# A change to a kernel

A Trainium2 kernel in raw Bass. Each change is traced through the code before it is run; then its result is given, and at the end why.

## The inputs

From the reference program:

~~~python
D_MODEL = 1024
BATCH = 1
SEQ = 512
DEPTH = 1
GRID_W = 64
CTX_LEN = 256
D_A = D_MODEL
HEAD_A = 64
H_A = D_A // HEAD_A
R_W = 64
R_A = 64
R_G = 128
SHIFT_W = 3
GN_EPS = 64e-5
D_B = D_MODEL
CHUNK = 128
G_B = 8
C_B = D_B // G_B
N_EXP = 16
CAP_FACTOR = 2
D_FF = 2 * D_MODEL
N_RWKV = 3 * D_A + 2 * R_W + 2 * R_A + R_G
N_IN = N_RWKV + 2 * D_B + 2 * D_MODEL
ALPHA = (2 * DEPTH) ** 0.25
BETA = (8 * DEPTH) ** -0.25
LN_EPS = 1e-5
_first_inputs = first_inputs
_narrow_inputs = first_inputs
DEPTH_2 = 2
N_EVEN = (DEPTH_2 + 1) // 2
N_ODD = DEPTH_2 // 2
EPS = 1e-6
DA_HEADS = 4
DA_HEAD_DIM = 64
DA_WIDTH = DA_HEADS * 2 * DA_HEAD_DIM
Q_BLOCK = 128
T5_BUCKETS = 32
T5_MAX_DIST = 128
LRU_WIDTH = D_MODEL // 2
LRU_BLOCKS = 8
LRU_BLOCK = LRU_WIDTH // LRU_BLOCKS
CONV_W = 4
CONV_PAD = (2, 1)
LRU_C = 8.0
EVEN_IN = 4 * DA_WIDTH + 2 * LRU_WIDTH
EVEN_MIX = DA_WIDTH + LRU_WIDTH
NA_HEADS = 16
NA_HEAD_DIM = 64
NA_WIDTH = NA_HEADS * NA_HEAD_DIM
NA_WIN_R = 8
NA_WIN_C = 16
def setup_inputs(seed=0):
    out = dict(first_inputs(seed))
    for name, value in second_inputs(seed + 1).items():
        if name != "x":
            out[name + "_2"] = value
    return out
def setup_inputs(seed=0):
    import zlib
    import numpy as np
    out = dict(_drawn_inputs(seed))
    spreads = {}
    factors = {'ada_b_2': 6.959,
     'norm_g_2': 8.0,
     'final_g_2': 8.519,
     't5_table_2': 8.0,
     'da_lam_2': 8.0,
     'da_subln_g_2': 8.0,
     'lru_conv_b_2': 8.0,
     'lru_w_a_2': 3.358,
     'lru_b_a_2': 47.69,
     'lru_b_x_2': 8.0,
     'na_rpb_2': 8.0}
    for name, (base, spread) in spreads.items():
        noise = np.random.default_rng([zlib.crc32(name.encode()), seed]).standard_normal(out[name].shape)
        drawn = base * np.exp(spread * noise) if base else spread * noise
        out[name] = __import__('jax').numpy.asarray(drawn.astype(out[name].dtype))
    for name, factor in factors.items():
        out[name] = (out[name] * factor).astype(out[name].dtype)
    return out
~~~

## The kernel

This version passes the check below. Parts that the changes do not touch are left out, as marked.

~~~python
from contextlib import ExitStack
import concourse.bass as bass
import numpy as np
from concourse import mybir
F32 = mybir.dt.float32
ALU = mybir.AluOpType
ACT = mybir.ActivationFunctionType
AX = mybir.AxisListType
P = 128
T, TC, D = 512, 256, 1024
TA = T + TC
KT = D // P
# ... lines 13 to 34 left out
        self.bank = [stack.enter_context(nc.psum_tensor(f"bank{i}", [P, 512], F32)) for i in range(8)]
# ... lines 36 to 51 left out
def start_at_one(nc, sems):
    with nc.Block() as block:
        @block.sync
        def _(sp):
            for sem in sems.values():
# ... lines 57 to 104 left out
class Conditioning:
# ... lines 106 to 110 left out
        self.row = k.sb(name + "_row", [P, 2, self.W], s)
# ... lines 112 to 139 left out
    def move_row(self, act, i):
# ... lines 141 to 143 left out
        act.activation(self.row[:, i % 2, :], self.k.bank[self.row_banks[i % 2]][:], ACT.Copy).then_inc(self.row_moved, 1)
    def add_bias(self, dve, chunks, at, bias):
        per = self.W // P
# ... lines 147 to 154 left out
        per = self.W // P
        self.out = bank[:, 0:per * len(chunks)]
        self.w = k.sb("ws_w", [P, 2, KT // 2, self.W], s)
        self.sums = k.sb("ws_sums", [P, self.SUMS, self.W], s)
# ... lines 159 to 192 left out
        per = self.W // P
# ... lines 194 to 200 left out
        per, which = self.W // P, self.chunks[chunks[0]][2]
# ... lines 202 to 205 left out
def stage_modulated_norm(k, hT, w_low, low_loaded, masks):
# ... lines 207 to 209 left out
    S = {n: k.sem("n1_" + n) for n in names}
    own_d, own_p = k.sem("n1_dve"), k.sem("n1_pool")
    with ExitStack() as s, nc.Block() as block:
# ... lines 213 to 222 left out
        sc = k.sb("sc", [P, KT, 3], s)
# ... lines 224 to 245 left out
        def _(act):
# ... lines 247 to 253 left out
            for j in range(KT):
                act.wait_ge(S["turned"], 2 * j + 2)
                act.wait_ge(S["scaled"], 1)
                act.activation(hT[:, j, T:TA], k.bank[2 + 2 * (j % 2)][:, 0:TC], ACT.Identity,
                               scale=sc[:, j, 1:2], bias=k.mod[:, j, 1:2]).then_inc(S["moved_c"], 1)
# ... lines 259 to 312 left out
    mm, shift_done = (k.sem("lr_" + x) for x in "mm shift_done".split())
# ... lines 314 to 347 left out
STEPS = TA // HEAD
CTX_STEPS = TC // HEAD
LEVELS = 5
MASK_COPIES = 5
def scan_masks(k, s):
    return dict(
        cum=k.sb("m_cum", [P, 2, 2, P], s),
        part=k.sb("m_part", [P, 2, 2, 2, HEAD], s),
# ... lines 356 to 378 left out
    def keep(view, base, pattern, mult, fill=0.0, op=ALU.is_ge):
# ... lines 380 to 385 left out
        for part in range(2):
# ... lines 387 to 403 left out
def copy_scan_masks(sp, m):
    lower, upper = slice(0, HEAD), slice(HEAD, P)
    sp.wait_ge(m["made"], 1)
    sp.dma_start(m["part"][upper], m["part"][lower]).then_inc(m["copied"], 16)
# ... lines 408 to 413 left out
class Scratch:
# ... lines 415 to 418 left out
    def take(self, pe, *what):
        n, R = len(self.nth), len(self.banks)
        self.nth[what] = n
        if n >= R:
            pe.wait_ge(self.moved[n % R], n // R)
        return self.banks[n % R]
    def fill(self, last, *what):
        last.then_inc(self.filled[self.nth[what] % len(self.banks)], 1)
# ... lines 427 to 432 left out
    def settled(self, eng, *what):
        n, R = self.nth[what], len(self.banks)
        eng.wait_ge(self.moved[n % R], n // R + 1)
def stage_scan(k, hT, th, da, sg, ya, spare, m, first_chunk, first_loaded):
    nc, A = k.nc, k.A
    bank = k.bank
# ... lines 439 to 442 left out
    S = {n: k.sem("scan_" + n) for n in names}
    own_d, own_p = k.sem("scan_dve"), k.sem("scan_pool")
    H = [slice(HEAD * h, HEAD * h + HEAD) for h in range(2)]
    O = H[::-1]
    XS, CS = slice(TC, TA), slice(0, TC)
    SEGMENTS = (CS, XS)
    GROUPS = STEPS // 4
    with ExitStack() as s:
# ... lines 451 to 464 left out
        bt = k.sb("bt", [P, 2, TA], s)
        kt = k.sb("kt", [P, 2, TA], s)
        sig = k.sb("sig", [P, 2, TA // P, P], s)
        qr = k.sb("qr", [P, 2, 2, 2, TA], s)
# ... lines 469 to 472 left out
        px = k.sb("px", [P, STEPS - CTX_STEPS, 2, 2, 2, HEAD], s)
        pc = k.sb("pc", [P, CTX_STEPS, 2, 2, HEAD], s)
        X = k.sb("X", [P, 2, 8, HEAD], s)
        XT = k.sb("XT", [P, GROUPS, 8, HEAD], s)
        pm = k.sb("pm", [P, 8, HEAD], s)
        tokK = k.sb("tokK", [P, STEPS, 2, HEAD], s)
        Z = k.sb("Z", [P, 2, 2, HEAD], s)
# ... lines 480 to 484 left out
        tokV = per_step(flat[:, 0:2 * TA])
        tokB = per_step(flat[:, 2 * TA:4 * TA])
        sqj = flat[:, 4 * TA:5 * TA]
        U = flat[:, 5 * TA:5 * TA + P].rearrange("p (d c) -> p d c", d=2)
        rn = flat[:, 5 * TA + P:5 * TA + 2 * P].rearrange("p (d c) -> p d c", d=2)
        ZG = k.sb("ZG", [P, 2, HEAD], s)[:]
        Y, RU, INV, INVT, PROJ = (bank[i] for i in range(5))
        DZ = RU[:, 2 * P:3 * P]
        sc = Scratch(k, "scratch", bank[5:8])
        block = s.enter_context(nc.Block())
        w_rkv = A["w_in"][0, :, 0:3 * D].rearrange("(i p) (s n c) -> p i s n c", p=P, s=3, n=KT)
        taps = A["shift_conv"][0, :, 0:3 * D].rearrange("w (s n c) -> n w s c", s=3, n=KT)
        vec = lambda name: A[name].rearrange("l (n c) -> n l c", c=P)
        r_k = A["r_k"][0].rearrange("(n h) c -> n (h c)", h=2)
# ... lines 499 to 503 left out
        live = lambda j: 0 <= j < KT
        cs = lambda n: slice(HEAD * n, HEAD * n + HEAD)
        TURNS = range(-1, KT + 1)
        level_no = lambda j, g, l: (j * GROUPS + g) * LEVELS + l + 1
        step_no = lambda j, n: j * STEPS + n + 1
        z_no = lambda j, n: j * (STEPS - 1) + n + 1
        z_scaled_no = lambda j, n: j * (STEPS - 2) + n
        y_no = lambda j, n: j * (STEPS - CTX_STEPS) + n - CTX_STEPS + 1
        K_X, K_V, R_X, V_X = range(4)
# ... lines 513 to 521 left out
        def part(n, d, l, i):
            if n < CTX_STEPS:
                return pc[:, n, d, l, :]
            return px[:, n - CTX_STEPS, d, l, i, :]
        @block.tensor
        def _(pe):
# ... lines 528 to 556 left out
            def project(j, which, piece):
                if not live(j):
                    return
                if piece == 0:
# ... lines 561 to 566 left out
                    if proj_no(j, which) > 1:
                        pe.wait_ge(S["shift"], shift_no(j, which - 1) if which else shift_no(j - 1, V_X))
# ... lines 569 to 588 left out
            def spread_inverse(j):
# ... lines 590 to 592 left out
                for i in range(2):
# ... lines 594 to 596 left out
                    sc.fill(last, "inverse", j, i)
            def cumulate(j, t):
# ... lines 599 to 604 left out
                o = sc.take(pe, "cum", j, t)
                for d in range(2):
                    if t < NC_:
                        tile = NX + t if d == 0 else NT - 1 - t
                    else:
                        tile = t - NC_ if d == 0 else NT - 1 - t
# ... lines 611 to 639 stand in the diff
                elif name == "B":
                    pe.wait_ge(S["be_done"], 2 * j + (g > 0) + 1)
                else:
                    pe.wait_ge(S["ke_done"], 2 * j + (g > 0) + 1)
                return sc.take(pe, "tok" + name, j, g)
            def turn_tokens(o, name, g, q):
                n, d = 4 * g + q // 2, q % 2
                src = (vjr if d else vj)[:, cs(n)] if name == "V" else (bt if name == "B" else kt)[:, d, cs(n)]
                for h in H:
                    last = mm(o[h, cs(q)], src[h], m["id64"][h], start=True, stop=True)
# ... lines 650 to 657 left out
            def multiply(j, g, q):
                for h, c in zip(H, O):
                    last = mm(INV[c, cs(q)], part(4 * g + q // 2, q % 2, 0, 0)[h], X[h, (j * GROUPS + g) % 2, q, :], start=True, stop=True)
                return last
            def product_ready(j, g, l):
                if l == 0:
                    sc.settled(pe, "x0", j, g)
                if level_no(j, g, l) > 1:
                    pe.wait_ge(S["x_done"], level_no(j, g, l) - 1)
            def product(j, g, l, sj, before, n):
                inverse, values, keys = live(j), live(sj) and before is not None and before >= CTX_STEPS, n is not None and n < STEPS - 1 and live(sj)
                if inverse:
                    product_ready(j, g, l)
                if values:
                    values_ready(sj, before)
                for q in range(8):
                    if inverse:
# ... lines 675 to 696 stand in the diff
                if live(j):
                    pe.wait_ge(S["mask"], level_no(j, g, LEVELS - 1))
                if live(tj):
                    pe.wait_ge(S["xt0_done"], tj * GROUPS + tg + 1)
                    o = sc.take(pe, "x0", tj, tg)
                for q in range(8):
                    if live(j):
                        for c in O:
                            last = mm(INVT[c, q * HEAD // 2:(q + 1) * HEAD // 2], pm[c, q, :], XT[c, g, q, HEAD // 2:HEAD], start=True, stop=True)
                    if live(tj):
                        for h, c in zip(H, O):
                            turned = mm(o[h, cs(q)], XT[c, tg, q, :], m["id64"][c], start=True, stop=True)
                if live(j):
                    last.then_inc(S["corr"], 1)
                if live(tj):
                    sc.fill(turned, "x0", tj, tg)
            def correct(j, g, l):
                if not live(j):
                    return
                pe.wait_ge(S["mask"], level_no(j, g, l))
                b, w = 2 << l, HEAD // 2
                into = lambda bank, half, q: bank[half, q * w:q * w + w].rearrange("p (n i) -> p n i", i=b)
                for q in range(8):
                    for h, c in zip(H, O):
                        mm(into(INV, h, q), XT[c, g, q, :], blocks(pm[c, q, :], b, 0), start=True, stop=True)
# ... lines 722 to 751 stand in the diff
                pe.wait_ge(S["r_neg"], step_no(j, n))
                if n % 4 == 0:
                    pe.wait_ge(S["x_done"], level_no(j, n // 4, LEVELS - 1))
                for d in range(2):
                    for h, c in zip(H, O):
                        last = mm(RU[h, cs(2 + d)], XT[c, n // 4, n % 4 * 2 + d, :], rn[c, d, :], start=False, stop=True, skip_group_check=True)
                last.then_inc(S["u_mm"], 1)
            def carry_ready(j, n):
                if n or j:
                    pe.wait_ge(S["z_done"], z_no(j, n) - 1)
                if n % 4 == 0:
                    sc.settled(pe, "tokK", j, n // 4)
                    sc.settled(pe, "tokV", j, n // 4)
            def carry(j, n, d):
                for h in H:
                    mm(DZ[h, cs(d)], tokK[h, n, d, :], tokV[h, n, d, :], start=(d == 0), stop=False, skip_group_check=True)
            def read_out(j, n):
# ... lines 769 to 773 left out
                if n < STEPS - 1:
                    for d in range(2):
                        for h in H:
# ... lines 777 to 781 left out
            def read_values(j, n, d, i):
                t = (STEPS - 1 - n) if d else n - CTX_STEPS
                left, right = ((Z[:, n % 2, d, :], qr[:, j % 2, 1, d, cs(n)]),
                               (tokV[:, n, d, :], part(n, d, 1, 1)),
                               (U[:, d, :], part(n, d, 0, 1)))[i]
                for h in H:
                    last = mm(Y[h, cs(t)], left[h], right[h], start=(n == CTX_STEPS and d == 0 and i == 0), stop=(i == 2), skip_group_check=True)
                return last
# ... lines 790 to 809 left out
            def spread_rstd(j):
                if not live(j):
                    return
                pe.wait_ge(S["rstd_wide"], j + 1)
                o = sc.take(pe, "rstd", j)
                for t in range(NX):
                    last = mm(o[:, t * P:t * P + P], ysq[:, t * P:t * P + P], k.ident[:], start=True, stop=True)
                sc.fill(last, "rstd", j)
            def gate(j):
                if live(j):
                    pe.wait_ge(S["g_loaded"], 16 * (j + 1))
                    o = sc.take(pe, "gate", j)
                    sc.fill(mm(o[:], g2j[:], sg[:], start=True, stop=True), "gate", j)
            def beside(j, at):
# ... lines 824 to 826 left out
                if at == (0, 0, 1):
                    project(b, K_X, 0)
                if at == (0, 1, 0):
                    project(b, K_X, 1)
# ... lines 831 to 844 stand in the diff
                    rates(b, 2)
                    to_tokens(j, "B", 0)
                if at == (0, 4, 0):
                    to_tokens(j, "K", 0)
                    decays(b, 0)
                if at == (0, 4, 1):
                    center(a)
                    decays(b, 1)
                    decays(b, 2)
# ... lines 854 to 872 stand in the diff
                if at == (1, 3, 1):
                    project(b, R_X, 1)
                if at == (1, 4, 1):
                    project(b, R_X, 2)
# ... lines 877 to 887 left out
                if at == (2, 2, 1):
                    scores(b, 0)
                    scores(b, 2)
# ... lines 891 to 900 left out
            BESIDE = {(0, 0): ("V", 0), (1, 0): ("V", 1), (1, 1): ("B", 1), (1, 2): ("K", 1), (1, 3): ("V", 2), (1, 4): ("B", 2),
                      (2, 0): ("K", 2)}
            for j in TURNS:
                for s in range(3):
                    sj, n = steps_of(j, s)
# ... lines 906 to 919 stand in the diff
                            solve(sj, n + l)
                            correct(j, s, l)
                            read_out(sj, n + l)
# ... lines 923 to 926 left out
        def _(sp):
# ... lines 928 to 954 left out
            for b in range(1, KT + 1):
# ... lines 956 to 965 left out
                if live(b):
                    sp.wait_ge(S["proj"], proj_no(b - 1, K_V))
# ... lines 968 to 977 left out
        def _(act):
            f = act.activation
            col = lambda j, c: pcol[:, j % 3, c:c + 1]
# ... lines 981 to 989 stand in the diff
                    f(U, RU[:, P:2 * P].rearrange("p (d v) -> p d v", d=2), ACT.Copy).then_inc(S["u_done"], 1)
            def rate(j, i):
                if not live(j):
                    return
                o = sc.read(act, "rate", j, i)
                if i == 0:
                    act.wait_ge(S["par_done"], j + 1)
                    if j:
                        act.wait_ge(S["be_done"], 2 * j)
                if i == 0:
                    last = f(ra[:, 0, XS], o[:], ACT.Sigmoid, bias=col(j, 14))
                elif i == 1:
# ... lines 1002 to 1040 left out
            def square(j):
                if live(j):
                    act.wait_ge(S["shift"], shift_no(j, K_V))
                    f(sqj, kj[:], ACT.Square, scale=col(j, 9)).then_inc(S["sq_done"], 1)
# ... lines 1045 to 1048 left out
            def widen(j):
                if live(j):
                    act.wait_ge(S["ss_inv"], j + 1)
                    f(sqj.rearrange("p (n c) -> p n c", c=HEAD), length[:].rearrange("p t h -> p (t h)").unsqueeze(2).to_broadcast([P, 2 * NT, HEAD]),
                      ACT.Copy).then_inc(S["inverse_wide"], 1)
            def blend(j):
                if live(j):
# ... lines 1056 to 1058 left out
                    f(kt[:], ra[:], ACT.Identity, scale=col(j, 10), bias=col(j, 16)).then_inc(S["t1_done"], 1)
# ... lines 1060 to 1069 left out
            def copy_y(j):
                if live(j):
                    act.wait_ge(S["y_mm"], y_no(j, STEPS - 1))
                    if j:
                        sc.settled(act, "gate", j - 1)
                    f(yj[:], Y[:], ACT.Copy).then_inc(S["y_copied"], 1)
# ... lines 1076 to 1088 left out
            def beside(j, at):
# ... lines 1090 to 1110 left out
                    deviation(a)
                if at == (1, 0, 1):
                    widen_rstd(a)
                if at == (1, 1, 0):
# ... lines 1115 to 1125 stand in the diff
                if at == (1, 4, 1):
                    x0(j, 2)
                    widen(b)
                if at == (2, 0, 0):
# ... lines 1130 to 1146 left out
            def widen_rstd(j):
                if live(j):
                    act.wait_ge(S["rstd_done"], j + 1)
                    f(ysq[:].rearrange("p (n c) -> p n c", c=HEAD), rstd[:].unsqueeze(2).to_broadcast([P, 2 * NX, HEAD]),
                      ACT.Copy).then_inc(S["rstd_wide"], 1)
            for j in TURNS:
                for s in range(3):
                    sj, n = steps_of(j, s)
# ... lines 1155 to 1162 left out
        def _(pool):
# ... lines 1164 to 1166 left out
            def xt0(j, g):
                if not live(j):
                    return
                pool.wait_ge(S["part_moved"], j * GROUPS + g + 1)
# ... lines 1171 to 1173 left out
                pool.wait_ge(own_p, j * GROUPS + g + 1)
                tt(o, o, wide(m["id64"][:]), ALU.add).then_inc(S["xt0_done"], 1)
            def new_k(j):
# ... lines 1177 to 1179 left out
                pool.wait_ge(S["shift"], shift_no(j, K_V))
                tt(kt[:, 0, :], kt[:, 0, :], kj[:], ALU.mult)
                tt(kt[:, 1, CS], kt[:, 1, CS], kj[:, CS][:, ::-1], ALU.mult)
                tt(kt[:, 1, XS], kt[:, 1, XS], kj[:, XS][:, ::-1], ALU.mult).then_inc(S["kf_done"], 1)
            def scaled_k(j, seg):
# ... lines 1185 to 1190 left out
                tt(kt[:, :, c], kt[:, :, c], bt[:, :, c], ALU.mult).then_inc(S["ke_done"], 1)
            def r_times_k(j):
                if not live(j):
                    return
                pool.wait_ge(S["rr_done"], j + 1)
                pool.wait_ge(S["ke_done"], 2 * j + 2)
# ... lines 1197 to 1201 left out
                tt(rkr[:, j % 2, :], qr[:, j % 2, 1, 0, XS], kt[:, 0, XS], ALU.mult).then_inc(S["rk_done"], 1)
            def reverse_v(j, seg):
                if not live(j):
                    return
                pool.wait_ge(S["shift"], shift_no(j, (K_V, V_X)[seg]))
# ... lines 1207 to 1221 left out
        def _(dve):
# ... lines 1223 to 1225 left out
            def mask(j, g, l):
                if live(j):
                    dve.wait_ge(S["prod"], level_no(j, g, l))
                    tt(pm[:], INV[:].rearrange("p (q t) -> p q t", q=8), m["level"][:, l, :].unsqueeze(1).to_broadcast([P, 8, HEAD]),
                       ALU.mult).then_inc(S["mask"], 1)
            def update(j, g, l):
                if not live(j):
                    return
                dve.wait_ge(S["corr"], level_no(j, g, l))
# ... lines 1235 to 1240 left out
                tt(x, x, z(INVT), ALU.subtract).then_inc(S["x_done"], 1)
            def state(j, n):
                if live(j) and n < STEPS - 1:
                    scale = lambda n: g2[:, j % 2, :, n:n + 1].to_broadcast([P, 2, HEAD])
                    new = Z[:, (n + 1) % 2]
                    dve.wait_ge(S["z_mm"], z_no(j, n))
                    if n == 0:
                        dve.wait_ge(S["g2_done"], j + 1)
                        tt(new, DZ.rearrange("p (d v) -> p d v", d=2), scale(n), ALU.mult).then_inc(S["z_done"], 1)
# ... lines 1250 to 1254 left out
                    if n + 1 < STEPS - 1:
                        dve.wait_ge(S["z_done"], z_no(j, n))
                        tt(ZG, new, scale(n + 1), ALU.mult).then_inc(S["z_scaled"], 1)
# ... lines 1258 to 1263 left out
            def shift(j, which):
                if not live(j):
                    return
                dve.wait_ge(S["proj"], proj_no(j, which))
                mine = Steps(dve, S["shift"], shift_no(j, which - 1) if which else SHIFTED * j)
                taps_of = lambda i: [col(j, 3 * t + i) for t in range(3)]
                if which == K_X:
                    if j:
                        dve.wait_ge(S["ke_done"], 2 * j)
                    shifted(mine, dve, [(kj[:, XS], PROJ[:], T)], taps_of(1))
                elif which == K_V:
                    if j:
                        sc.settled(dve, "tokV", j - 1, 0)
                    parts_ = ((kj[:, CS], PROJ[:, 0:TC], taps_of(1)), (vj[:, CS], PROJ[:, TC:2 * TC], taps_of(2)))
                    for dst, z, w in parts_:
                        mine.then(ts(dst, z, w[1], None, ALU.mult))
                    mine.settle()
                    for dst, z, w in parts_:
                        mine.then(stt(dst[:, 1:TC], z[:, 0:TC - 1], w[0], dst[:, 1:TC], ALU.mult, ALU.add))
                    mine.settle()
                    for dst, z, w in parts_:
                        mine.then(stt(dst[:, 0:TC - 1], z[:, 1:TC], w[2], dst[:, 0:TC - 1], ALU.mult, ALU.add))
                    mine.settle()
                elif which == R_X:
                    shifted(mine, dve, [(rj[:], PROJ[:], T)], taps_of(0))
                else:
                    if j:
                        sc.settled(dve, "tokV", j - 1, 1)
                        sc.settled(dve, "tokV", j - 1, 2)
                    shifted(mine, dve, [(vj[:, XS], PROJ[:], T)], taps_of(2))
# ... lines 1294 to 1297 left out
            def parts(j, n):
                if not live(j):
                    return
                z = sc.read(dve, "score", j, n)
                if n >= CTX_STEPS:
                    if j:
                        dve.wait_ge(S["y_mm"], y_no(j - 1, n))
                    last = tt(px[:, n - CTX_STEPS].rearrange("p d l i t -> p (d l i t)"), z[:],
                              m["part"][:].rearrange("p d l i t -> p (d l i t)"), ALU.mult)
                else:
                    if j:
                        dve.wait_ge(S["z_mm"], z_no(j - 1, n + 1))
                    for i in range(2):
                        last = tt(pc[:, n + i], z[:, 4 * HEAD * i:4 * HEAD * (i + 1)].rearrange("p (d l t) -> p d l t", d=2, l=2),
                                  m["part"][:, :, :, 0, :], ALU.mult)
                sc.free(last, "score", j, n)
# ... lines 1314 to 1337 left out
            def scaled_b(j, seg):
                if live(j):
                    dve.wait_ge(S["ke_done"], 2 * j + seg + 1)
                    c = SEGMENTS[seg]
                    tt(bt[:, :, c], bt[:, :, c], ra[:, :, c], ALU.mult).then_inc(S["be_done"], 1)
            def scaled_q(j, seg):
# ... lines 1344 to 1349 stand in the diff
                if not live(j):
                    return
                for t in range(NC_, NT):
                    sc.settled(dve, "cum", j, t)
                own.then(tt(qr[:, j % 2, 1, 0, XS], qr[:, j % 2, 1, 0, XS], rj[:], ALU.mult))
                by_step = lambda v: v.rearrange("p (n t) -> p n t", t=HEAD)
                tt(by_step(qr[:, j % 2, 1, 1, XS]), by_step(rj[:])[:, ::-1, :], by_step(qr[:, j % 2, 0, 1, XS])[:, :, ::-1],
                   ALU.mult).then_inc(S["rr_done"], 1)
            def decay_over_step(j):
                if live(j):
                    sc.settled(dve, "cum", j, NT - 1)
                    tt(g2[:, j % 2], eh[:, :, 0:STEPS - 1], eh[:, :, 1:STEPS], ALU.mult).then_inc(S["g2_done"], 1)
# ... lines 1362 to 1374 left out
            def gated(j):
                if live(j):
                    z = sc.read(dve, "gate", j)
                    dve.wait_ge(S["yn_done"], j + 1)
# ... lines 1379 to 1410 stand in the diff
                if at == (2, 0, 1):
                    unit_k(b)
                if at == (2, 1, 0):
                    shift(b, R_X)
                if at == (2, 1, 1):
                    rate_times_kk(b)
                if at == (2, 2, 0):
                    scaled_b(b, 0)
                    scaled_q(b, 0)
                if at == (2, 2, 1):
                    parts(b, 0)
                    parts(b, 2)
                if at == (2, 3, 0):
                    decay_over_step(b)
                if at == (2, 3, 1):
# ... lines 1426 to 1434 stand in the diff
                    for l in range(LEVELS):
                        mask(j, s, l)
                        beside(j, (s, l, 0))
                        update(j, s, l)
                        if l < 4:
                            state(sj, n + l)
# ... lines 1441 to 1443 left out
    bank = k.bank
# ... lines 1445 to 1456 left out
    at = {o[:2]: i for i, o in enumerate(outs)}
# ... lines 1458 to 1466 left out
    S = {n: k.sem("mg_" + n) for n in names}
# ... lines 1468 to 1477 left out
        row = k.sb("gt1_row", [P, D], s)
# ... lines 1479 to 1679 left out
def stage_route(k, x1, xn, aff, affinity, ring, w_in):
    nc, A, bank = k.nc, k.A, k.bank
    names = """w_in stats std sc2_made rows_mm rows_moved normed turned moved_a moved_d logits shifted e_done aff_done a_turned
        a_moved stored""".split()
    S = {n: k.sem("rt_" + n) for n in names}
    own_d = k.sem("rt_dve")
    with ExitStack() as s, nc.Block() as block:
# ... lines 1687 to 1703 left out
        def _(act):
            for i in range(4):
                act.wait_ge(S["rows_mm"], i + 1)
                act.activation(rows[:, i // 2, 512 * (i % 2):512 * (i % 2) + 512], bank[4 + i][:], ACT.Copy).then_inc(S["rows_moved"], 1)
            act.wait_ge(S["stats"], NX + 1)
            act.activation(rs[:], mv[:, :, 1], ACT.Sqrt, bias=eps[:, 0:1]).then_inc(S["std"], 1)
            for j in range(0, KT, 2):
                act.wait_ge(S["turned"], j + 1)
                act.activation(hT[:, j, :], bank[j][:], ACT.Copy).then_inc(S["moved_a"], 1)
# ... lines 1713 to 1773 left out
def stage_experts(k, x1, xn, aff, affinity, ring, w_in, hT, ev_w, ev_loaded):
    nc, A, bank = k.nc, k.A, k.bank
# ... lines 1776 to 1779 left out
    S = {n: k.sem("ex_" + n) for n in names}
# ... lines 1781 to 1783 left out
    with ExitStack() as s, nc.Block() as block:
# ... lines 1785 to 1789 left out
        part = k.sb("ex_part", [P, 3, NX, 2], s)
# ... lines 1791 to 1801 left out
        row = k.sb("gt2_row", [P, D], s)
# ... lines 1803 to 1943 left out
        def _(act):
            def gathered(q):
                for half in range(2):
                    act.wait_ge(S["gathered"], 2 * q + half + 1)
                    act.activation(xe[:, 4 * half:4 * half + 4, :].rearrange("p a c -> p (a c)"), bank[GATHER[half]][:],
                                   ACT.Copy).then_inc(S["gx_moved"], 1)
            def turned(q, f):
                act.wait_ge(S["hid_turned"], q * NF + f + 1)
                act.activation(hidT[:, 4 * f:4 * f + 4, :].rearrange("p a c -> p (a c)"), bank[TURN[f]][:],
                               ACT.Copy).then_inc(S["hidT_made"], 1)
            gathered(0)
            for q in range(PAIRS):
# ... lines 1956 to 1960 left out
                if q < PAIRS - 1:
                    act.wait_ge(S["gathered"], 2 * q + 3)
                    act.activation(xe[:, 0:4, :].rearrange("p a c -> p (a c)"), bank[GATHER[0]][:], ACT.Copy).then_inc(S["gx_moved"], 1)
                turned(q, 0)
                if q < PAIRS - 1:
                    act.wait_ge(S["gathered"], 2 * q + 4)
                    act.activation(xe[:, 4:8, :].rearrange("p a c -> p (a c)"), bank[GATHER[1]][:], ACT.Copy).then_inc(S["gx_moved"], 1)
# ... lines 1968 to 1972 left out
            def root_of_square(t):
# ... lines 1974 to 1976 left out
                act.activation(ss[:, t:t + 1], ss[:, t:t + 1], ACT.Sqrt, scale=1.0 / D, bias=eps[:, 1:2]).then_inc(S["root"], 1)
            def unit_rows(t):
                act.wait_ge(S["inverse"], t + 1)
                act.activation(xn[:, t, :], x1[:, t, :], ACT.Copy, scale=ss[:, t:t + 1]).then_inc(S["xn_made"], 1)
# ... lines 1981 to 1997 left out
        def _(dve):
# ... lines 1999 to 2009 left out
            def ranks(q):
# ... lines 2011 to 2025 left out
                dve.tensor_tensor(rank[:], part[:, 0], part[:, 2], ALU.add).then_inc(S["ranked"], 1)
# ... lines 2027 to 2115 left out
def stage_rms_mod(k, x, hT, layer, by_columns=False):
    nc, bank = k.nc, k.bank
    base = 48 + 24 * layer
    S = {n: k.sem(f"rms{layer}_" + n) for n in "eps_made square std normed turned moved_d moved_a gain_made".split()}
# ... lines 2120 to 2125 left out
    with ExitStack() as s, nc.Block() as block:
# ... lines 2127 to 2131 left out
        def _(act):
# ... lines 2133 to 2136 left out
            act.activation(ss[:], ss[:], ACT.Sqrt, scale=1.0 / D, bias=eps[:, 0:1]).then_inc(S["std"], 1)
# ... lines 2138 to 2169 left out
def stage_project_out(k, mixT, x, w_out, layer, ahead=()):
    nc, bank = k.nc, k.bank
    base = 48 + 24 * layer + 2 * KT
    S = {n: k.sem(f"po{layer}_" + n) for n in "w1_in diag_made row_mm row_moved made gated".split()}
# ... lines 2174 to 2176 left out
    with ExitStack() as s, nc.Block() as block:
        w = k.sb(f"po{layer}_w", [P, 2, KT, 512], s)
        diag = k.sb(f"po{layer}_diag", [P, KT, P], s)
        row = k.sb(f"po{layer}_row", [P, 2, 512], s)
        part = k.sb(f"po{layer}_part", [P, 2, 512], s)
# ... lines 2182 to 2209 left out
        def _(dve):
# ... lines 2211 to 2217 left out
            for i in range(2 * NX):
                h, n = i // NX, i % NX
                dve.wait_ge(S["made"], i + 1)
                dve.tensor_tensor(part[:, i % 2, :], bank[i % 6][:], row[:, h, :], ALU.mult).then_inc(S["gated"], 1)
# ... lines 2222 to 2224 left out
def stage_even_mixer(k, hT, mixT, w, w_loaded, retired):
    nc, A, bank = k.nc, k.A, k.bank
# ... lines 2227 to 2230 left out
    S = {n: k.sem("ev_" + n) for n in names}
# ... lines 2232 to 2238 left out
    with ExitStack() as s, nc.Block() as block:
# ... lines 2240 to 2327 left out
        def _(pe):
# ... lines 2329 to 2347 left out
            def score(j, n):
                if n == 0:
                    pe.wait_ge(S["qkv_moved"], 1 + j * 3 + 2)
                pe.wait_ge(S["scored"], 1 + j * 8 + 2 * n)
# ... lines 2352 to 2363 left out
            def values(j, n):
# ... lines 2365 to 2414 left out
        def _(act):
# ... lines 2416 to 2419 left out
            f(sp_t[:, 1, :], sp_t[:, 0, :], ACT.Exp, scale=-1.0).then_inc(S["small_in"], 1)
# ... lines 2421 to 2423 left out
            def move_xb(t):
                act.wait_ge(S["proj"], 1 + t * 6 + 1)
                act.wait_ge(S["conv_done"], 1 + t)
                f(xp[:, 2:2 + T], bank[0][:], ACT.Copy).then_inc(S["xb_moved"], 1)
# ... lines 2428 to 2433 left out
            def gates(j):
# ... lines 2435 to 2440 left out
                for d in range(2):
                    f(a[:, d, :], gate[:, d, :], ACT.Exp, scale=cols[:, 9 + d:10 + d]).then_inc(S["a_done"], 1)
                for d in range(2):
                    f(th[:, d, :], gate[:, d, :], ACT.Tanh, scale=cposj[:, d:d + 1]).then_inc(S["tanh_done"], 1)
# ... lines 2445 to 2449 left out
            def moved(j, n):
                act.wait_ge(S["attn_turned"], 1 + j * 4 + n + 1)
                act.wait_ge(S["pv"], 1 + j * 4 + max(n - 1, 0))
                f(attnT[:, n % 2, :], bank[4][:], ACT.Copy).then_inc(S["attnT_moved"], 1)
            def step(j, more):
# ... lines 2455 to 2478 left out
                f(ss[:], ss[:], ACT.Sqrt, scale=1.0 / P, bias=eps[:, 0:1]).then_inc(S["std"], 1)
# ... lines 2480 to 2486 left out
        def _(dve):
# ... lines 2488 to 2523 left out
            def score(own, j, n):
                view = bias[:, j, T - P - n * P:2 * T - P - n * P]
                for m in range(2):
                    dve.wait_ge(S["logits"], 1 + j * 8 + 2 * n + m + 1)
                    stt(l[:, n % 2, m, :], bank[2 + m][:], HEAD ** -0.5, view, ALU.mult, ALU.add).then_inc(S["scored"], 1)
                dve.wait_ge(S["scored"], 1 + j * 8 + 2 * n + 2)
# ... lines 2530 to 2593 left out
def stage_odd_mixer(k, hT, mixT, w, w_loaded):
    nc, A, bank = k.nc, k.A, k.bank
# ... lines 2596 to 2598 left out
    S = {n: k.sem("na_" + n) for n in names}
# ... lines 2600 to 2615 left out
    with ExitStack() as s, nc.Block() as block:
# ... lines 2617 to 2653 left out
        def _(pool):
# ... lines 2655 to 2678 left out
            with pool.Fori(1, PAIRS // 2) as i:
                for p in range(2):
                    pool.wait_ge(bias_in[p], i * 256 + 256)
                    pool.wait_ge(S["scored"], 1 + i * 16 + 8 * p - 8)
                    add_mask(p)
        @block.tensor
        def _(pe):
# ... lines 2686 to 2708 left out
            def score(j, p, n):
                if n == 0:
                    pe.wait_ge(S["qk_moved"], 1 + j * 2 + 2)
                pe.wait_ge(S["scored"], 1 + j * 8 + 2 * n)
# ... lines 2713 to 2715 left out
            def turn(j, n):
                for h in range(2):
                    pe.wait_ge(S["p_done"], 1 + j * 8 + 2 * n + h + 1)
                    pe.wait_ge(S["pT_moved"], 1 + j * 8 + 2 * max(n - 1, 0) + (h + 1 if n else 0))
                    for c, (at, size, _, half) in enumerate(CHUNKS[n]):
                        o, keys = bank[4 + h][rows_of(half), c * P:c * P + P], l[:, n % 2, h, at:at + size]
# ... lines 2722 to 2726 left out
            def values(j, p, n):
# ... lines 2728 to 2759 left out
        def _(act):
            f = act.activation
            def move_v(j, p):
                act.wait_ge(S["proj"], 1 + j * 4 + 3)
                f(v[:, p].rearrange("p n c -> p (n c)"), bank[2][:], ACT.Copy).then_inc(S["v_moved"], 1)
# ... lines 2765 to 2804 left out
        def _(dve):
# ... lines 2806 to 2819 left out
            def score(own, j, p, n):
                for h in range(2):
# ... lines 2822 to 2824 left out
                    stt(z, bank[h][:, 0:width(n)], HEAD ** -0.5, masked[:, p, h, FORM[n], 0:width(n)], ALU.mult, ALU.add).then_inc(S["scored"], 1)
# ... lines 2826 to 2864 left out
    S = {n: k.sem("fin_" + n) for n in "g_in eps_made square std scaled done stored".split()}
# ... lines 2866 to 2956 left out
~~~

## The check

Each version is built for the chip and then run in the instruction-level simulator with its race detector on. The run must end, and the outputs must be finite and agree with the reference within bounds. A version can fail by a data race, a semaphore race, a deadlock, NaN or inf, wrong values, a read of memory that it has not written, or a refusal by the build. The simulator fills memory that was never written with NaN and refuses most reads of bytes that still belong to an earlier tile.

## Change 1, to the kernel above

~~~diff
--- before.py
+++ after.py
@@ -611,29 +611,27 @@
                     last = mm(o[:, 2 * P * d:2 * P * d + 2 * P], sig[:, d, tile, :], m["cum"][:, d].rearrange("p i t -> p (i t)"),
                               start=True, stop=True)
                 sc.fill(last, "cum", j, t)
+            def scores_ready(j, seg):
+                pe.wait_ge(S["ke_done"], 2 * j + seg + 1)
+                pe.wait_ge(S["be_done"], 2 * j + seg + 1)
+                pe.wait_ge(S["q_done"], 2 * j + seg + 1)
             def scores(j, n):
                 if not live(j):
                     return
-                seg = n >= CTX_STEPS
-                if n in (0, CTX_STEPS):
-                    pe.wait_ge(S["ke_done"], 2 * j + seg + 1)
-                    pe.wait_ge(S["be_done"], 2 * j + seg + 1)
-                    pe.wait_ge(S["q_done"], 2 * j + seg + 1)
-                o = sc.take(pe, "score", j, n)
-                if seg:
-                    z = o[:].rearrange("p (d l i t) -> p d l i t", d=2, l=2, i=2)
+                if n == 0:
+                    scores_ready(j, 0)
+                z = sc.take(pe, "score", j, n)[:].rearrange("p (n d l t) -> p n d l t", n=2, d=2, l=2)
+                for i in range(2):
                     for d in range(2):
                         for l, left in enumerate((bt, kt)):
                             for h in H:
-                                last = mm(z[h, d, l], left[h, d, cs(n)], qr[h, j % 2, :, d, cs(n)], start=True, stop=True)
-                else:
-                    z = o[:].rearrange("p (n d l t) -> p n d l t", n=2, d=2, l=2)
-                    for i in range(2):
-                        for d in range(2):
-                            for l, left in enumerate((bt, kt)):
-                                for h in H:
-                                    last = mm(z[h, i, d, l], left[h, d, cs(n + i)], qr[h, j % 2, 0, d, cs(n + i)], start=True, stop=True)
+                                last = mm(z[h, i, d, l], left[h, d, cs(n + i)], qr[h, j % 2, 0, d, cs(n + i)], start=True, stop=True)
                 sc.fill(last, "score", j, n)
+            def score_part(o, j, n, d, l):
+                z = o[:].rearrange("p (d l i t) -> p d l i t", d=2, l=2, i=2)
+                for h in H:
+                    last = mm(z[h, d, l], (bt, kt)[l][h, d, cs(n)], qr[h, j % 2, :, d, cs(n)], start=True, stop=True)
+                return last
             def take_tokens(j, name, g):
                 if name == "V":
                     pe.wait_ge(S["vr_done"], 2 * j + (g > 0) + 1)
@@ -675,22 +673,32 @@
                         last = multiply(j, g, q)
                         if q == 7:
                             last.then_inc(S["prod"], 1)
-                    if values and q < 6:
-                        y = read_values(sj, before, q // 3, q % 3)
+                    if values and q not in (5, 6):
+                        i = min(q, 5)
+                        y = read_values(sj, before, i // 3, i % 3)
+                        if i == 5:
+                            y.then_inc(S["y_mm"], 1)
+                    if keys and q in (5, 6):
                         if q == 5:
-                            y.then_inc(S["y_mm"], 1)
-                    if keys and q >= 6:
-                        if q == 6:
                             carry_ready(sj, n)
-                        carry(sj, n, q - 6)
-            def product_beside_tokens(j, g, l, name, group):
-                if not live(j):
+                        carry(sj, n, q - 5)
+            def product_beside_tokens(j, g, l, name, group, sj, n):
+                keys = n is not None and live(sj)
+                if not live(j):
+                    if keys:
+                        carry_ready(sj, n)
+                        for d in range(2):
+                            carry(sj, n, d)
                     return
                 product_ready(j, g, l)
                 o = take_tokens(j, name, group)
                 for q in range(8):
                     last = multiply(j, g, q)
                     turned = turn_tokens(o, name, group, q)
+                    if keys and q in (5, 6):
+                        if q == 5:
+                            carry_ready(sj, n)
+                        carry(sj, n, q - 5)
                 last.then_inc(S["prod"], 1)
                 sc.fill(turned, "tok" + name, j, group)
             def correct_last(j, g, tj, tg):
@@ -722,30 +730,46 @@
                     for c in O:
                         last = mm(into(INVT, c, q), pm[c, q, :], blocks(XT[c, g, q, :], b, 1), start=True, stop=True)
                 last.then_inc(S["corr"], 1)
-            def right_side(j, n):
-                if not live(j):
-                    return
+            def right_ready(j, n):
                 if n:
                     pe.wait_ge(S["u_done"], step_no(j, n - 1))
                 elif j:
                     pe.wait_ge(S["u_done"], step_no(j, 0) - 1)
                 if n % 4 == 0:
                     sc.settled(pe, "tokV", j, n // 4)
-                if n < CTX_STEPS:
-                    sc.settled(pe, "score", j, n // 2 * 2)
-                else:
-                    sc.settled(pe, "score", j, n)
-                if n:
+                sc.settled(pe, "score", j, n // 2 * 2 if n < CTX_STEPS else n)
+            def right_part(j, n, i, d):
+                alone = n == STEPS - 1
+                left, right = ((part(n, d, 1, 0), tokV[:, n, d, :]), (qr[:, j % 2, 0, d, cs(n)], Z[:, n % 2, d, :]))[i]
+                if i == 1 and d == 0:
                     pe.wait_ge(S["z_done"], z_no(j, n - 1))
-                alone = n == STEPS - 1
-                for d in range(2):
-                    for h in H:
-                        last = mm(RU[h, cs(d)], part(n, d, 1, 0)[h], tokV[h, n, d, :], start=(alone and d == 0), stop=(n == 0), skip_group_check=True)
-                if n:
+                for h, c in zip(H, O):
+                    last = mm(RU[c, cs(d)], left[h], right[h], start=(alone and i == d == 0), stop=(i == 1 or n == 0), skip_group_check=True)
+                return last
+            def right_side(j, n):
+                if not live(j):
+                    return
+                right_ready(j, n)
+                for i in range(2 if n else 1):
                     for d in range(2):
-                        for h in H:
-                            last = mm(RU[h, cs(d)], qr[h, j % 2, 0, d, cs(n)], Z[h, n % 2, d, :], start=False, stop=True, skip_group_check=True)
+                        last = right_part(j, n, i, d)
                 last.then_inc(S["r_mm"], 1)
+            def right_side_beside_scores(j, n, tj, tn):
+                if live(j):
+                    right_ready(j, n)
+                if live(tj):
+                    if tn == CTX_STEPS:
+                        scores_ready(tj, 1)
+                    o = sc.take(pe, "score", tj, tn)
+                for q in range(4):
+                    if live(j) and (n or q < 2):
+                        last = right_part(j, n, q // 2, q % 2)
+                        if q == (3 if n else 1):
+                            last.then_inc(S["r_mm"], 1)
+                    if live(tj):
+                        scored = score_part(o, tj, tn, q // 2, q % 2)
+                if live(tj):
+                    sc.fill(scored, "score", tj, tn)
             def solve(j, n):
                 if not live(j):
                     return
@@ -831,14 +855,9 @@
                     bonus(j)
                 if at == (0, 1, 1):
                     project(b, K_X, 2)
-                if at == (0, 2, 0):
+                if at == (0, 2, 1):
                     project(b, K_X, 3)
-                    scores(j, 4)
-                if at == (0, 2, 1):
-                    scores(j, 5)
-                    scores(j, 6)
                 if at == (0, 3, 0):
-                    scores(j, 7)
                     rates(b, 0)
                 if at == (0, 3, 1):
                     rates(b, 1)
@@ -854,19 +873,15 @@
                     project(b, K_V, 0)
                 if at == (1, 0, 0):
                     variance(a)
+                if at == (1, 0, 1):
                     project(b, K_V, 1)
-                if at == (1, 0, 1):
+                if at == (1, 1, 0):
                     project(b, K_V, 2)
-                if at == (1, 1, 0):
+                    spread_rstd(a)
+                if at == (1, 1, 1):
                     project(b, K_V, 3)
-                    spread_rstd(a)
+                if at == (1, 2, 1):
                     gate(a)
-                if at == (1, 2, 0):
-                    scores(j, 8)
-                    scores(j, 9)
-                if at == (1, 2, 1):
-                    scores(j, 10)
-                    scores(j, 11)
                 if at == (1, 3, 0):
                     project(b, R_X, 0)
                     squares(b)
@@ -906,14 +921,12 @@
                     for l in range(LEVELS):
                         at_step = n + l if l < 4 else None
                         if (s, l) in BESIDE:
-                            product_beside_tokens(j, s, l, *BESIDE[s, l])
-                            if live(sj) and at_step is not None:
-                                carry_ready(sj, at_step)
-                                for d in range(2):
-                                    carry(sj, at_step, d)
+                            product_beside_tokens(j, s, l, *BESIDE[s, l], sj, at_step)
                         else:
                             product(j, s, l, sj, n + l - 1 if l else None, at_step)
-                        if l < 4:
+                        if l < 4 and s < 2:
+                            right_side_beside_scores(sj, n + l, j, 4 + 4 * s + l)
+                        elif l < 4:
                             right_side(sj, n + l)
                         beside(j, (s, l, 0))
                         if l < 4:
@@ -981,9 +994,7 @@
             def negate(j, n):
                 if live(j):
                     act.wait_ge(S["r_mm"], step_no(j, n))
-                    for h, c in zip(H, O):
-                        last = f(rn[c], RU[h, 0:P].rearrange("p (d v) -> p d v", d=2), ACT.Copy, scale=-1.0)
-                    last.then_inc(S["r_neg"], 1)
+                    f(rn, RU[:, 0:P].rearrange("p (d v) -> p d v", d=2), ACT.Copy, scale=-1.0).then_inc(S["r_neg"], 1)
             def solved(j, n):
                 if live(j):
                     act.wait_ge(S["u_mm"], step_no(j, n))
@@ -1115,11 +1126,12 @@
                     tokens(j, "B", 1)
                 if at == (1, 2, 0):
                     tokens(j, "K", 1)
+                if at == (1, 2, 1):
                     square(b)
                 if at == (1, 3, 0):
                     tokens(j, "V", 2)
+                if at == (1, 3, 1):
                     part_moved(j, 2)
-                if at == (1, 3, 1):
                     root(b)
                 if at == (1, 4, 0):
                     tokens(j, "B", 2)
@@ -1344,6 +1356,8 @@
                 if not live(j):
                     return
                 c = SEGMENTS[seg]
+                if seg:
+                    dve.wait_ge(S["rr_done"], j + 1)
                 tt(qr[:, j % 2, 0, 0, c], qr[:, j % 2, 0, 0, c], kkj[:, c], ALU.mult)
                 tt(qr[:, j % 2, 0, 1, c], qr[:, j % 2, 0, 1, c], kkj[:, c][:, ::-1], ALU.mult).then_inc(S["q_done"], 1)
             def scaled_r(j):
@@ -1379,32 +1393,22 @@
                     sc.free(stt(ya[:, j, :], yj[:], col(j, 13), z[:], ALU.add, ALU.mult), "gate", j)
             def beside(j, at):
                 a, b = j - 1, j + 1
+                if at[0] < 2 and at[1] < 4 and at[2] == 0:
+                    parts(j, 4 + 4 * at[0] + at[1])
                 if at == (0, 0, 0):
                     params(b)
-                if at == (0, 1, 0):
+                if at == (0, 1, 1):
                     bonus(j)
-                if at == (0, 2, 0):
-                    parts(j, 4)
-                if at == (0, 2, 1):
-                    parts(j, 5)
-                    parts(j, 6)
+                if at == (0, 3, 0):
                     shift(b, K_X)
-                if at == (0, 3, 0):
-                    parts(j, 7)
                 if at == (1, 0, 0):
                     inverse_deviation(a)
-                if at == (1, 1, 0):
+                if at == (1, 1, 1):
                     normed(a)
-                if at == (1, 1, 1):
+                if at == (1, 2, 0):
+                    shift(b, K_V)
+                if at == (1, 3, 0):
                     gated(a)
-                    shift(b, K_V)
-                if at == (1, 2, 0):
-                    parts(j, 8)
-                    parts(j, 9)
-                if at == (1, 2, 1):
-                    parts(j, 10)
-                    parts(j, 11)
-                if at == (1, 3, 0):
                     clamp(b)
                 if at == (1, 4, 0):
                     invert(b)
@@ -1426,9 +1430,9 @@
                     scaled_r(b)
                 if at == (2, 4, 0):
                     scaled_b(b, 1)
+                    scaled_q(b, 1)
                 if at == (2, 4, 1):
                     shift(b, V_X)
-                    scaled_q(b, 1)
             for j in TURNS:
                 for s in range(3):
                     sj, n = steps_of(j, s)
~~~

### Trace

1. The diff in order:
   - `scores` keeps only the two-step context form. `scores_ready` and `score_part` are split out of it (scratch banks 5 to 7; `ke_done`, `be_done`, `q_done`).
   - `product` issues carries at q 5 and 6 and the last value read at q 7. `product_beside_tokens` takes the carries inside its loop (bank RU, DZ columns).
   - `right_side` becomes `right_ready` plus `right_part`, which writes half `c` of RU instead of half `h` and moves the `z_done` wait. `right_side_beside_scores` interleaves it with a score.
   - PE `beside` moves pieces of `project`, `spread_rstd` and `gate`. The main loop calls the fused routine for s < 2.
   - `negate` becomes one 128-partition ACT copy. `square` and `part_moved` move later.
   - `scaled_q` for seg 1 waits `rr_done` and runs earlier. DVE `beside` moves `parts`, `bonus`, `shift`, `normed` and `gated`.

2. Does the swapped half keep the values? Before, RU[h] was copied to rn[c]. Now `mm(RU[c, cs(d)], left[h], right[h], ...)` puts the result in half c, and `f(rn, RU[:, 0:P]...)` copies straight. `solve` still reads `XT[c]` with `rn[c]` into `RU[h, cs(2 + d)]`. Operands start at partition 0 or 64, as in `multiply`, which already crosses halves. The values agree.

3. Do the carries keep their flags? `carry` starts bank RU at d = 0 for both halves, then d = 1 writes its own columns with start off. `right_part` comes later on PE with start off, so it overwrites columns whose bits are clear. At step 11 there is no carry (`n < STEPS - 1`), and `start=(alone and i == d == 0)` starts each half once. In the value loop, q 0 to 4 and 7 give i = 0 to 5, with `y_mm` on i = 5. Six reads are kept, and accumulation is sound.

4. Can the earlier scores meet unready operands? STEPS = 12 and CTX_STEPS = 4. The fused call at (s, l) takes score 4 + 4s + l: 4 at (0,0), 7 at (0,3), 8 at (1,0), 11 at (1,3). Score 4 waits for all three semaphores at 2j + 2. `q_done` comes from `scaled_q(b, 1)` at DVE (2,4,0) of the previous turn, and `rr_done` from `scaled_r` at (2,3,1). These are earlier on DVE, so no cycle forms. `scaled_q` overwrites `qr[..., 0, 1, XS]`, which `scaled_r` reads, and the new wait covers that.

5. Does `parts` overwrite live `px`? The `steps_of` body is left out. The consumption of group n // 4 after level 4, and K/V groups settled before their steps, fit the mapping s = 0: (j-1, 8), s = 1: (j, 0), s = 2: (j, 4). `parts(j, 11)` at (1,3) waits `y_mm` for (j-1, 11), issued in the product at (0,4). `parts(j, 8)` at (1,0) needs the values of step 8 from (0,1). Both are earlier, so these waits are met.

6. Can the three scratch banks lock? Around (1,2): K1, score 10, gate, V2, score 11, then whatever `squares` takes. V2 needs K1 moved (ACT (1,2,0)). Score 11 needs score 10 moved (DVE (1,2,0)). The sixth needs gate moved, and `gated` runs at DVE (1,3,0) after `parts(j, 11)`, whose score is already filled. At (1,1): B1, score 9, rstd; `normed` at (1,1,1) comes before gate asks for that bank. No cycle appears.

7. The shifted projections: K_X piece 3 at PE (0,2,1) precedes DVE `shift` at (0,3,0). K_V piece 3 at (1,1,1) precedes its shift at (1,2,0). `square` at ACT (1,2,1) follows. Project R_X at (1,3,0) waits for that shift. All are in order.

8. What did the moved `z_done` wait protect? The removed code waited `z_done` at `z_no(j, n - 1)` before any write to RU. Now the i = 0 writes precede it: `if i == 1 and d == 0: pe.wait_ge(S["z_done"], ...)`. For n = 1 to 10, `carry_ready` has already waited `z_no(j, n) - 1`, the same number, before that step's carry. For n = 0 nothing is moved: no wait on Z stood there.

9. Step 11 has no carry, since `keys` requires `n < STEPS - 1`. Is DVE still in bank RU then? `state(j, 10)` passes `n < STEPS - 1`, waits `z_mm`, and takes DZ = RU[:, 256:384] into the next Z. Its main lines are left out, but n = 0 prints the read of DZ, and the state for later steps must read DZ too. Its release is `z_done` = 11j + 11. At (0,3) `right_part(sj, 11, 0, 0)` writes RU[:, 0:64] with start on, before that wait.

10. Does another wait order it? `product(j, 0, 3, ...)` waits `x_done` of level 2, but DVE issues `update(j, 0, 2)` first and `state(sj, 10)` after, so that count says nothing of the state. `u_done` of step 10 comes from ACT. Score 11 of the old j was moved a turn earlier. The take for score 7 waits on the tile three places back, a tile DVE or ACT moved no later than (0,2,0), again before the state. `y_mm` belongs to PE. `values_ready` is left out; reading values of step 10 needs Z made by step 9, tokV and U, none of which requires the state of step 10. When j is not live the inverse and score waits vanish too, leaving even less order.

11. Correction to the weight of step 9: the bytes differ, columns 0 to 127 against 256 to 383. The Trainium skill's PSUM page says a TensorE write and a VectorE read in one bank × quadrant collide whatever the columns, and asks for guarding by bank. A clear of written-bits does not change DZ data, so the harm is a bank conflict, not a wrong sum by itself. In time, PE has about 28 small matmuls between `x_done` and the write, so an actual overlap may be rare. An ordering check still finds no edge.

12. Forecast: no deadlock, unwritten read or value change was found. The place with most weight is the first RU write of step 11 against the DVE read of DZ for step 10, formerly closed by the wait at the head of `right_side`. The doubt is the unseen `values_ready` and whether disjoint columns of one bank count. A data race by PSUM bank is the likelier result.

Verdict before the run: it fails with a data race (chance of passing: 35 in 100).

### Result

The version failed with a data race.

~~~text
PsumBankConflict: PSUM bank conflict (core 0): PE WRITE(bank1) and the earlier PE WRITE(bank1) both use PSUM bank 1, partitions 64-95, and nothing orders them: the earlier instruction is PE instruction #723 and engine PE is only synchronized with PE instructions through #683. PSUM collision: two Tensor Engine matmuls from different row tiles (stationary operands at SBUF partitions 64 and 0, tiling mode 64x64) write the same PSUM bank quadrant (partitions 64-127 and 64-127) without ordering. The PE array runs different row tiles of one tiling mode concurrently; on trn2 this is NRT error 1004 (PSUM_COLLISION) at 4 or more fp32 columns per matmul and silently wrong sums at 1-2 columns.
Prior Instruction I-1199 :  PE Matmult out=[dt.float32@bank1_set+33088:[[512, 64], [1, 64]]] in=[dt.float32@x1_set+262208:[[4096, 64], [1, 64]], dt.float32@tokK_set+98368:[[1536, 64], [1, 64]]] start_tensor_calc=False stop_tensor_calc=False tile_size=(64, 64) tile_position=(64, 64) 
Current Instruction I-1207 :  PE Matmult wait:S[scratch_moved0]>=12 out=[dt.float32@bank1_set+32768:[[512, 64], [1, 64]]] in=[dt.float32@x1_set:[[4096, 64], [1, 64]], dt.float32@pc_set+64:[[1024, 64], [1, 64]]] start_tensor_calc=False stop_tensor_calc=True tile_size=(64, 64) tile_position=(0, 64) 
~~~

## Trying a fix

The message pairs two PE writes of bank1 (RU), partitions 64-127. I-1199 is `carry`, step 0, d = 1: rows from partition 64 (`tokK`) into DZ. I-1207 is `right_part(j, 0, 0, 0)`: row tile 0 (`pc` offset 64, l = 1) into `RU[c, cs(d)]`, c the other half. Its wait is `scratch_moved0`; PE knows PE only through #683, the carry is #723. The old `RU[h, cs(d)]` used the carry's row tile per half, so the swap is the fault. `solve` needs crossed `rn`, so `negate` must cross again. A semaphore after each carry would be a larger repair. Likewise the moved `z_done` wait leaves step 11, which has no carry, writing bank1 while DVE likely still reads DZ of step 10; it must wait before its first write.

~~~diff
--- before.py
+++ after.py
@@ -742,8 +742,8 @@
                 alone = n == STEPS - 1
                 left, right = ((part(n, d, 1, 0), tokV[:, n, d, :]), (qr[:, j % 2, 0, d, cs(n)], Z[:, n % 2, d, :]))[i]
-                if i == 1 and d == 0:
+                if d == 0 and i == (0 if alone else 1):
                     pe.wait_ge(S["z_done"], z_no(j, n - 1))
-                for h, c in zip(H, O):
-                    last = mm(RU[c, cs(d)], left[h], right[h], start=(alone and i == d == 0), stop=(i == 1 or n == 0), skip_group_check=True)
+                for h in H:
+                    last = mm(RU[h, cs(d)], left[h], right[h], start=(alone and i == d == 0), stop=(i == 1 or n == 0), skip_group_check=True)
                 return last
             def right_side(j, n):
@@ -995,5 +995,7 @@
                 if live(j):
                     act.wait_ge(S["r_mm"], step_no(j, n))
-                    f(rn, RU[:, 0:P].rearrange("p (d v) -> p d v", d=2), ACT.Copy, scale=-1.0).then_inc(S["r_neg"], 1)
+                    for h, c in zip(H, O):
+                        last = f(rn[c], RU[h, 0:P].rearrange("p (d v) -> p d v", d=2), ACT.Copy, scale=-1.0)
+                    last.then_inc(S["r_neg"], 1)
             def solved(j, n):
                 if live(j):
~~~

Carry and right side now write each half of RU from the same row tile, where queue order suffices, and `solve` changes row tile only after `r_neg`. For step 11 the count 11j + 11 comes from `state(j, 10)`, which needs nothing from step 11, and the wait moves only ahead of two score parts, so no cycle is expected. The remaining risk is another fault in the many moved calls that the early stop hid. Chance of passing: 77 in 100.

The patched version passed the check.

The run confirms that one row tile per half removes the reported conflict, though the patched version was not run on a chip. It cures the fault, giving up the single 128-partition `negate` copy and step 11's early i = 0 writes. The step 11 wait was never tested alone. It moves not "only ahead of two score parts" but also ahead of the two i = 0 right parts. That step 11 runs in the fused routine rests on the unprinted `steps_of`.

## Why change 1 failed

The rule comes from the message, and the Trainium skill's PSUM page agrees: TensorE writes from different row tiles of one tiling mode may not hit one bank and quadrant unordered. Before the change, `carry` and `right_side` wrote each half from one row tile, and the crossed writes in `solve` waited for `r_neg`, hence for `r_mm`.

A chip could be harmed where the two writes overlap: error 1004 at 4 or more columns; each matmul writes 64.

The trace in hindsight. The class was right but the cause was wrong: the trace blamed a DVE read of DZ at step 11, while the message names two PE writes at step 0.

Step 2 met the deciding line and closed it on values and `multiply`. It never compared row tiles with `carry`. Step 3's flag reading holds in queue order, but its "accumulation is sound" goes too far, since two writes it relies on were not ordered.

The counts recomputed (11j + 11, and 28 matmuls) hold. Step 5's mapping rests on the unprinted `steps_of`, and step 10 on the unprinted `values_ready`.

The step 9 suspicion was not tested alone: the failing run stopped at another pair, and the patched version waits `z_done` before step 11's first RU write, so its pass neither confirms nor refutes it.

To carry over. When a change alters the row tile or output half of a matmul, or moves it next to others, list each matmul writing that bank and quadrant with its row tile (the operands' start partition). Writes from different row tiles of one tiling mode into one bank and quadrant must be ordered by a semaphore wait, direct or through another engine, or by an explicit drain, even on one TensorE queue.
